# A change to a kernel

A Trainium2 kernel in Tile. Each change is traced through the code before it is run; then its result is given, and at the end why.

## The inputs

From the reference program:

~~~python
D_MODEL = 1024
BATCH = 1
SEQ = 1024
DEPTH = 1
DEC_BATCH = 8
DEC_SEQ = 16
PAST_LEN = 1024
CHUNK = 64
Q_BLOCK = 128
D_MIX = D_MODEL
HEAD_DIM = 64
SB_HEADS = D_MIX // (4 * HEAD_DIM)
SB_WIDTH = SB_HEADS * HEAD_DIM
FOX_HEADS = D_MIX // (4 * HEAD_DIM)
FOX_WIDTH = FOX_HEADS * HEAD_DIM
SSD_INNER = D_MIX - SB_WIDTH - FOX_WIDTH
SSD_HEAD_DIM = 64
SSD_HEADS = SSD_INNER // SSD_HEAD_DIM
SSD_GROUPS = 2
SSD_HEADS_PER_GROUP = SSD_HEADS // SSD_GROUPS
SSD_STATE = 128
SSD_CONV = 4
SSD_CHUNK = CHUNK
CONV_DIM = SSD_INNER + 2 * SSD_GROUPS * SSD_STATE
IN_SIZES = (SB_WIDTH, SB_WIDTH, SB_WIDTH, FOX_WIDTH, FOX_WIDTH, FOX_WIDTH, FOX_HEADS, SSD_INNER, CONV_DIM, SSD_HEADS)
N_IN = 3 * SB_WIDTH + 3 * FOX_WIDTH + FOX_HEADS + SSD_INNER + CONV_DIM + SSD_HEADS
MEM_LEN = 256
X_HEADS = 4
X_HEAD_DIM = D_MODEL // X_HEADS
D_FF = ((8 * D_MODEL + 3 * 256 - 1) // (3 * 256)) * 256
EPS = 1e-6
kernel_name = 'hybrid_sb_ssd_fox_stream_step'
~~~

The reference program's inputs, by name, type and shape:

~~~text
x_prompt: float32 [1, 1024, 1024]
x_sample: float32 [8, 16, 1024]
cache_sb_k: float32 [1, 8, 1024, 4, 64]
cache_sb_v: float32 [1, 8, 1024, 4, 64]
cache_fox_k: float32 [1, 8, 1024, 4, 64]
cache_fox_v: float32 [1, 8, 1024, 4, 64]
cache_fox_logf: float32 [1, 8, 1024, 4]
state_ssm: float32 [1, 8, 8, 64, 128]
state_conv: float32 [1, 8, 3, 1024]
cache_mem_k: float32 [1, 8, 256, 4, 256]
cache_mem_v: float32 [1, 8, 256, 4, 256]
mem_prompt: float32 [1, 256, 1024]
norm_mix_g: float32 [1, 1024]
w_in: float32 [1, 1024, 3084]
fox_b_f: float32 [1, 4]
conv_w: float32 [1, 4, 1024]
conv_b: float32 [1, 1024]
dt_bias: float32 [1, 8]
a_log: float32 [1, 8]
d_skip: float32 [1, 8]
ssd_norm_g: float32 [1, 512]
w_out: float32 [1, 1024, 1024]
norm_x_g: float32 [1, 1024]
mem_norm_g: float32 [1, 1024]
wq_x: float32 [1, 1024, 1024]
wk_x: float32 [1, 1024, 1024]
wv_x: float32 [1, 1024, 1024]
wo_x: float32 [1, 1024, 1024]
norm_ffn_g: float32 [1, 1024]
w_gate: float32 [1, 1024, 2816]
w_up: float32 [1, 1024, 2816]
w_down: float32 [1, 2816, 1024]
final_norm_g: float32 [1024]
~~~

## The kernel

This version passes the check below. Parts that the changes do not touch are left out, as marked.

~~~python
from contextlib import ExitStack, nullcontext
import concourse.bass as bass
import concourse.tile as tile
from concourse import mybir
from concourse.masks import make_identity
from concourse._compat import with_exitstack
F32 = mybir.dt.float32
F32R = mybir.dt.float32r
I32 = mybir.dt.int32
AF = mybir.ActivationFunctionType
ALU = mybir.AluOpType
AX = mybir.AxisListType.X
PSUM = bass.MemoryType.PSUM
DRAM = bass.MemoryType.DRAM
P = 128
D = 1024
KT = D // P
SEQ = 1024
DEC_B = 8
DEC_S = 16
PAST = 1024
T = SEQ + DEC_B * DEC_S
NBLK = T // P
CW = 384
GW = (256, 320)
GB = (0, 4, 9)
HT = T // 2
NCH = T // CW
DFF = 2816
NFT = DFF // P
EPS = 1e-6
NEG = -float(2.0 ** 100)
QS = 0.125
# ... lines 34 to 40 left out
GROUP = 4000
PIECE = 256
NL, NR = 3, 19
# ... lines 44 to 51 left out
C_SQ, C_SK, C_SV, C_FQ, C_FK, C_FV, C_Z, C_XBC, C_DT = 0, 256, 512, 768, 1024, 1280, 1540, 2052, 3076
def f32(x):
    return x.bitcast(F32)
@with_exitstack
def tile_hybrid_step(ctx: ExitStack, tc: tile.TileContext, a: dict):
    nc = tc.nc
    ACT, DVE, POOL, PE, SP = nc.scalar, nc.vector, nc.gpsimd, nc.tensor, nc.sync
    cst = ctx.enter_context(tc.tile_pool(name="cst", bufs=1))
    sm = ctx.enter_context(tc.tile_pool(name="sm", bufs=12))
    left, right, over, acts = (ctx.enter_context(ExitStack()) for _ in range(4))
# ... lines 62 to 68 left out
    ring = over.enter_context(tc.tile_pool(name="ring", bufs=3, side="right"))
# ... lines 70 to 72 left out
    pso = ctx.enter_context(tc.tile_pool(name="pso", bufs=PO_, space=PSUM))
# ... lines 74 to 76 left out
    def f_pool(name, bufs, side="left"):
        return tc.tile_pool(name=name, bufs=bufs, side=side, reuse_waits="tile")
# ... lines 79 to 81 left out
        return wsp.tile([P, T], dt, tag="ws", name="ws")
# ... lines 83 to 90 left out
    def pd():
        return ps_t(psd, "d")
    def pS():
        return ps_t(pss, "s")
    def pT():
        return ps_t(pst, "t")
    o_all = ps_t(pso, "o")
# ... lines 98 to 103 left out
    def pool_tt(out, in0, in1, op):
        for a0, a1 in pieces_of(out.shape[1]):
            POOL.tensor_tensor(out=out[:, a0:a1], in0=in0[:, a0:a1], in1=in1[:, a0:a1], op=op)
    def small(n, dt=F32):
        return sm.tile([P, 16], dt, tag="sm", name="sm")[:, :n]
    xm = act_t(F32)
    for i in range(2):
        SP.dma_start(out=xm[:, i * D:(i + 1) * D], in_=a["mem_prompt"][0, i * P:(i + 1) * P, :])
    rows = xc_t()
    for i, g in enumerate(("norm_mix_g", "norm_x_g", "norm_ffn_g", "mem_norm_g", "conv_b")):
        SP.dma_start(out=rows[8 * i:8 * i + 8, :P], in_=a[g][0].rearrange("(k p) -> k p", p=P))
    SP.dma_start(out=rows[40:72, :P], in_=a["conv_w"][0].rearrange("i (k p) -> (i k) p", p=P))
# ... lines 116 to 118 left out
        SP.dma_start(out=first_raw[-1].rearrange("p (k n) -> p k n", n=512),
                     in_=a["wk_x"][0][k0 * P:(k0 + 2) * P, 0:512].rearrange("(k p) n -> p k n", p=P))
# ... lines 121 to 124 left out
    mhalf = cst.tile([P, 1], F32, name="mhalf")
# ... lines 126 to 131 left out
        POOL.affine_select(out=t0[:, :P], in_=t0[:, :P], compare_op=op, fill=NEG, base=0,
                           pattern=[[-1, P]], channel_multiplier=1)
# ... lines 134 to 159 left out
        DVE.tensor_tensor(out=quad, in0=quad, in1=fold.unsqueeze(1).to_broadcast([P, 2, 16]), op=ALU.mult)
# ... lines 161 to 174 left out
        DVE.tensor_tensor(out=base[:, 96:128], in0=base[:, 224:256], in1=base[:, 256:288], op=ALU.max)
# ... lines 176 to 204 left out
    h_sc = dram([T, D], F32, "hsc")
    hid_sc = dram([NFT, P, T], F32, "hidsc")
    def rstd_of(ss, n, inv):
        v, r, t, r2 = small(n), small(n), small(n), small(n)
        POOL.tensor_scalar(v, ss, inv, EPS, ALU.mult, ALU.add)
        POOL.tensor_tensor(out=r, in0=v, in1=mhalf.to_broadcast([P, n]), op=ALU.pow)
        DVE.scalar_tensor_tensor(t, r, -0.5, r, ALU.mult, ALU.mult)
        DVE.tensor_tensor(out=t, in0=t, in1=v, op=ALU.mult)
        DVE.scalar_tensor_tensor(r2, t, 1.5, r, ALU.add, ALU.mult)
        return r2
    def norm_T(xs, g, hl, width, inplace=None):
        n = len(xs)
        xn = xs if inplace is not None else [ws_t() for _ in range(n)]
        ss = small(n)
        for i in range(n):
            ACT.activation(inplace if inplace is not None else xn[i][:, :D], xs[i], AF.Square,
                           accum_out=ss[:, i:i + 1])
# ... lines 222 to 225 left out
        hi, lo = hl()
# ... lines 227 to 234 left out
    def act_pair(width=CW):
        hi, lo = act_t(), act_t()
# ... lines 237 to 240 left out
    def split_into(hi, lo, raw, eng=POOL):
# ... lines 242 to 246 left out
    def split_unit(raw, n):
        hi, lo = unit_pair()
# ... lines 249 to 252 left out
    def w_unit(srcs, k0, nk, raw=None, pair=None, eng=POOL):
# ... lines 254 to 264 left out
        hi, lo = pair or unit_pair()
        for i, r in enumerate(raws):
            sl = slice(i * nk_ * n, (i + 1) * nk_ * n)
# ... lines 268 to 270 left out
    def mm3(out, ah, al, bh, bl, start, stop):
        PE.matmul(out, ah, bh, start=start, stop=False)
        PE.matmul(out, ah, bl, start=False, stop=False)
        PE.matmul(out, al, bh, start=False, stop=stop)
    def together(emits):
        with tc.high_priority(GROUP):
            first = emits[0]()
# ... lines 278 to 314 left out
    def x_rows(blk, c0=0, n=D):
# ... lines 316 to 333 left out
        DVE.tensor_tensor(out=y, in0=y, in1=t, op=ALU.mult)
        DVE.tensor_tensor(out=q, in0=y, in1=y, op=ALU.mult)
# ... lines 336 to 345 left out
        for _ in g:
            pass
    def weave(main, fill, n, key=None):
        for _ in main:
# ... lines 350 to 354 left out
    def norm_in(c):
        xs = []
# ... lines 357 to 360 left out
        def hl():
# ... lines 362 to 364 left out
    def split(hi, lo, src, scale=None):
# ... lines 366 to 371 left out
    def consume_qk(i, nb, scale, pk=None, sk=None):
        def consume(c, ps):
            hl = [sg_t(F32R)[:, :CW] for _ in range(2)]
# ... lines 375 to 395 left out
    def proj_v(m, c0, pv, sv, extra=0):
# ... lines 397 to 412 left out
        for t, i, x0, x1 in ((qs, iq, 0, 1), (kh, ik, 0, 0), (kl, ik, 1, 1)):
# ... lines 414 to 416 left out
        SP.dma_start(out=vt, in_=v_sc[m][0:SEQ, h * 64:(h + 1) * 64].rearrange("(k p) d -> p k d", p=P))
# ... lines 418 to 420 left out
        for c0, w, emit in pieces:
# ... lines 422 to 433 left out
        for c0, w, fk in fkb:
            ACT.activation(sp[:, c0:c0 + w], fk, AF.Identity, bias=fq, scale=-1.0)
        for i, (c0, w, emit) in enumerate(pieces):
# ... lines 437 to 451 left out
            (DVE if e == "D" else POOL).tensor_scalar(s, s, mx[:, 5:6], None, ALU.mult)
        return sp
    def prompt_rows(m, qs, kh, kl, qb, fcb=None, fq=None):
# ... lines 455 to 457 left out
        for c0 in range(0, n, 512):
            w = min(512, n - c0)
            def emit(ps, c0=c0, w=w):
                q = qs[:, qb * P:(qb + 1) * P]
                last = c0 + w == n
# ... lines 463 to 470 left out
    def prompt_av(h, qp, w0, w1, vt, kt_row):
# ... lines 472 to 483 left out
        for k0 in range(0, nk // 2, 2):
            n = min(2, nk // 2 - k0)
            pfs = [weights_T(k0 + i) for i in range(n)]
            def one(i, j, start):
                last = k0 + i == nk // 2 - 1
                q_, sl = (slice(P, 256), slice(256, 384)) if last and j else (slice(0, 256), slice(j * 256, j * 256 + 256))
# ... lines 490 to 495 left out
        hl = sg_t(F32R).rearrange("p (x t) -> p x t", x=2)[0:64]
# ... lines 497 to 505 left out
        SP.dma_start(out=f32(mix_sc[kt_row, :, r0:r0 + 64, qp * 256:(qp + 1) * 256]).rearrange("x d t -> d x t"),
                     in_=f32(hl))
    def sg2_t(dt=F32):
        return ptp.tile([P, 256], dt, tag="so", name="so", bufs=4)
    def prompt_units(m, h, fcb_of=None):
# ... lines 511 to 515 left out
        def row(qb):
            load()
            qs, kh, kl, _ = env["st"]
# ... lines 519 to 550 left out
        SP.dma_start(out=a["p_fox_logf"][0, 0].rearrange("(k p) h -> p k h", p=P), in_=lf[:, 0:8, :])
        SP.dma_start(out=a["s_fox_logf"][0].rearrange("b q h -> (b q) h"), in_=lf[:, 8, :])
        lp, tri = sg_t(), sg_t()
        SP.dma_start(out=lp[:, :256], in_=a["cache_fox_logf"][0].rearrange("b (c k) h -> (b c) (k h)", k=64))
        triu, ones, before = (tri[:, i * P:(i + 1) * P] for i in range(3))
        POOL.memset(tri[:, :384], 1.0)
        POOL.affine_select(out=triu, in_=triu, compare_op=ALU.is_ge, fill=0.0, base=0, pattern=[[1, P]],
                           channel_multiplier=-1)
        b3 = before.rearrange("p (b t) -> p b t", t=16)
        POOL.affine_select(out=b3, in_=b3, compare_op=ALU.is_ge, fill=0.0, base=-1, pattern=[[16, 8], [1, 16]],
                           channel_multiplier=-1)
        POOL.affine_select(out=b3, in_=b3, compare_op=ALU.is_ge, fill=0.0, base=0, pattern=[[-16, 8], [0, 16]],
                           channel_multiplier=1)
# ... lines 564 to 573 left out
        for hf in range(2):
# ... lines 575 to 578 left out
        SP.dma_start(out=fc_sc, in_=fr[0:4, :SEQ])
# ... lines 580 to 585 left out
        for out, src in ((x8, lf[:, 8, :]), (t8, tot)):
# ... lines 587 to 593 left out
        DVE.tensor_tensor(out=lp[:, 256:512].rearrange("p (h k) -> p h k", h=4),
                          in0=lp[:, 256:512].rearrange("p (h k) -> p h k", h=4),
                          in1=tp[:, 0:4].unsqueeze(2).to_broadcast([P, 4, 64]), op=ALU.add)
# ... lines 597 to 599 left out
        DVE.tensor_tensor(out=n8, in0=n8, in1=tp[:32, 32:48], op=ALU.add)
        SP.dma_start(out=fs_sc.rearrange("h b (c k) -> (b c) h k", k=64),
                     in_=lp[:, 256:512].rearrange("p (h k) -> p h k", h=4))
        SP.dma_start(out=fn_sc, in_=n8)
        yield
        y8 = sg2_t()
        DVE.tensor_tensor(out=y8[0:32, :P].rearrange("p (b t) -> p b t", t=DEC_S),
                          in0=n8.unsqueeze(1).to_broadcast([32, 8, DEC_S]),
                          in1=bmask32.unsqueeze(2).to_broadcast([32, 8, DEC_S]), op=ALU.mult)
# ... lines 609 to 614 left out
        SP.dma_start(out=t[:, :SEQ], in_=fc_sc[h:h + 1, :].to_broadcast([P, SEQ]))
# ... lines 616 to 656 left out
        SP.dma_start(out=sct, in_=a["state_conv"][0].rearrange("b i c -> (b i) c"))
# ... lines 658 to 666 left out
        def f(blk, ps):
            t, zt = sg2_t(), sg_t()
            gate(zt[:, :256], ps[:, :256], t, 0.5)
            SP.dma_start(out=z_sc[blk * P:(blk + 1) * P, n * 256:(n + 1) * 256], in_=zt[:, :256])
            if n == 0:
                DVE.tensor_tensor(out=dts[:, blk, :], in0=ps[:, 256:264], in1=hb[:, 4:12], op=ALU.add)
# ... lines 673 to 679 left out
    def mem_proj(xm, aux):
        mh, ml = act_pair(256)
        drain(norm_T([xm[:, i * D:(i + 1) * D] for i in range(2)], g_mem, lambda: (mh, ml), 256, xm[:, 2 * D:]))
# ... lines 683 to 685 left out
        for n, (w, j, k0, sc, out) in enumerate(work):
# ... lines 687 to 692 left out
            for i in range(2):
                for k in range(2):
                    sl = slice(i * P, (i + 1) * P)
# ... lines 696 to 703 left out
    def decode_units(m):
        ck = (a["cache_sb_k"], a["cache_fox_k"])[m][0].rearrange("b k h d -> b k (h d)")
        cv = (a["cache_sb_v"], a["cache_fox_v"])[m][0].rearrange("b k h d -> b k (h d)")
# ... lines 707 to 764 left out
        def av(p, w, hold):
# ... lines 766 to 785 left out
            for hf in range(2):
                raws = []
                for b2 in range(2):
                    raw = ring.tile([P, 1056], F32, tag=("wh", "wl")[b2], name="vr")
# ... lines 790 to 804 left out
            hl = sg2_t(F32R)[:, :128].rearrange("p (n x t) -> p n x t", n=2, x=2)
# ... lines 806 to 810 left out
    def ssd_gen():
# ... lines 812 to 821 left out
        SP.dma_start(out=gB, in_=a["ssd_norm_g"].to_broadcast([P, 512]))
        ACT.activation(gB, gB, AF.Copy, scale=0.5)
        POOL.memset(sc[:, 1024:1544], 1.0)
        POOL.affine_select(out=triu, in_=triu, compare_op=ALU.is_ge, fill=0.0, base=0, pattern=[[1, P]],
                           channel_multiplier=-1)
        bt3 = btri.rearrange("p (b t) -> p b t", t=DEC_S)
        bo3 = bones.rearrange("p (b t) -> p b t", t=DEC_S)
        POOL.affine_select(out=bt3, in_=bt3, compare_op=ALU.is_ge, fill=0.0, base=0,
                           pattern=[[DEC_S, DEC_B], [1, DEC_S]], channel_multiplier=-1)
        POOL.affine_select(out=bt3, in_=bt3, compare_op=ALU.is_ge, fill=0.0, base=0,
                           pattern=[[-DEC_S, DEC_B], [0, DEC_S]], channel_multiplier=1)
# ... lines 833 to 839 left out
        DVE.tensor_tensor(out=av.rearrange(d3, h=8), in0=dts,
                          in1=negA.unsqueeze(1).to_broadcast([P, NBLK, 8]), op=ALU.mult)
# ... lines 842 to 852 left out
        DVE.tensor_tensor(out=te, in0=ps[:, 128:200], in1=acum, op=ALU.subtract)
# ... lines 854 to 858 left out
        at = sg2_t()
        DVE.tensor_copy(at[:72, :P], ps[:72, :P])
        SP.dma_start(out=ac_sc, in_=at[:72, :P])
# ... lines 862 to 885 left out
        def prepare(i, A, B):
            xT, br, zt, Bn, cb, xn, xd, xe, xD = views(A, B)
            hs = slice(8 * i, 8 * i + 8)
# ... lines 889 to 918 left out
                (DVE if CBE[g] == "D" else POOL).tensor_tensor(out=b3, in0=b3, in1=cb[:, g * P:(g + 1) * P].unsqueeze(1).to_broadcast([P, 4, P]),
                                  op=ALU.mult)
        def states(i, A, B, t1):
            xT, br, zt, Bn, cb, xn, xd, xe, xD = views(A, B)
            hs = slice(8 * i, 8 * i + 8)
# ... lines 924 to 935 left out
            else:
                hs_, cps = [], []
                for g, t in enumerate(st8):
# ... lines 939 to 941 left out
                    cv = bass.AP(cp.tensor, cp.offset, [list(cp.ap[0]), [144, 8], [1, 16]])
# ... lines 943 to 946 left out
                for hf in range(2):
# ... lines 948 to 955 left out
                    for b in range(4):
# ... lines 957 to 960 left out
                        h0 = sg_t()
                        ACT.copy(h0, tp)
                        for g in range(2):
                            PE.matmul(yo[:, g * 256:(g + 1) * 256], cps[g][:, bb * P:(bb + 1) * P],
                                      h0[:, g * 256:(g + 1) * 256], start=bb == 0 and g == 0, stop=bb == 7,
                                      skip_group_check=True)
# ... lines 967 to 980 left out
        def outputs(i, A, B, t1):
# ... lines 982 to 988 left out
            ss = small(1)
# ... lines 990 to 992 left out
        def write(i, t1):
# ... lines 994 to 996 left out
            hi, lo = t1.bitcast(F32R), sg_t(F32R)
# ... lines 998 to 1001 left out
        order, last = [8, 0, 1, 2, 3, 4, 5, 6, 7], None
        A, nxt = load(order[0]), None
        B = act_t(F32)
# ... lines 1005 to 1012 left out
        for n, i in enumerate(order):
# ... lines 1014 to 1033 left out
            last = (i, t1)
            if n == 8:
                final.append(lambda: write(i, t1))
            if n < 8:
# ... lines 1038 to 1040 left out
                A, B = A1, B1
# ... lines 1042 to 1052 left out
    first = dense_T(w_in, uc, [(C_SQ, consume_qk(0, 0, QS)), (C_SQ + P, consume_qk(1, 1, QS)),
                               (C_SK, consume_qk(2, 0, None, p_k[0], s_k[0]))])
    drain(first)
    drain(dense_T(w_in, uc, [(C_SK + P, consume_qk(3, 1, None, p_k[0], s_k[0]))]))
    drain(proj_v(0, C_SV, p_v[0], s_v[0]))
    def fill_s():
# ... lines 1059 to 1065 left out
        for o in ORD:
            if o == "z1":
                for hd in range(4):
                    tc.keep_in_program_order(
                        SP.dma_start(out=fs4.rearrange("(b h) i k -> b h i k", h=4)[:, hd],
                                     in_=fs_sc[hd].unsqueeze(1).to_broadcast([DEC_B, 4, PAST])))
# ... lines 1072 to 1076 left out
            elif o == "dt":
# ... lines 1078 to 1081 left out
    def mixed(m, at, fc, nxt):
        heads = [prompt_units(m, h, fc) for h in range(4)]
        loads = [load for _, load in heads[1:]] + [nxt]
        out = []
        for h, (units, _) in enumerate(heads):
            for i, (rows, av) in enumerate(units):
                if i == 3 and loads[h]:
                    rows = [lambda f=rows[0], load=loads[h]: (load(), f())[1]] + rows[1:]
                out.append((rows, av))
        for i, u in reversed(list(enumerate(decode_units(m)))):
            out.insert(at[i], u)
        return out, heads[0][1]
    h = []
    def more_h(n):
        for b in range(len(h), min(len(h) + n, NBLK)):
            h.append(st_t(F32) if b < 8 else xc_t()[:, :D])
            SP.dma_start(out=h[b], in_=x_rows(b))
    u1, load1 = mixed(1, AT1, fcb_of, lambda: more_h(HN))
    u0, _ = mixed(0, AT0, None, load1)
# ... lines 1101 to 1108 left out
    acc = 0.0
    for k, _ in enumerate(pipeline(u0, LAG0, u1, LAG1)):
        acc += RATE[1] if done[0] else RATE[0]
        while acc >= 1.0:
            with hp("ssd" if done[0] else "dense"):
                next(fill, None)
            acc -= 1.0
    def add_rows(w, k0, rows, h, ahead=0):
        for j in range(2):
            units = [w_unit([(w, j * 512, 512)], k0 + k, 2) for k in (0, 2)]
            sl = slice(j * 512, (j + 1) * 512)
            ps = {}
            def half(blk, k0):
                if k0 == 0:
                    ps[blk] = (pd, pS)[blk % 2]()
                for k in (k0, k0 + 1):
                    hi, lo = rows(k, blk)
                    wh, wl = units[k // 2]
                    mm3(ps[blk], hi, lo, wh[:, k % 2, :], wl[:, k % 2, :], k == 0, k == 3)
                if k0:
                    DVE.tensor_tensor(out=h[blk][:, sl], in0=h[blk][:, sl], in1=ps.pop(blk), op=ALU.add)
            for blk in range(NBLK + ahead):
                if blk < NBLK:
                    half(blk, 0)
                    yield
                if blk >= ahead:
                    half(blk - ahead, 2)
                    yield
    def pair_of(t):
        return [t(F32R) for _ in range(2)]
    def finish_rows(w, k0, rows, h, homes, after, n):
        units = [[w_unit([(w, j * 512, 512)], k0 + k, 2, pair=pair and pair_of(pair), eng=eng)
                  for k, (pair, eng) in zip((0, 2), homes[2 * j:])] for j in range(2)]
        todo = []
        def behind():
            while todo:
                yield from todo.pop(0)
        run = iter(())
        for blk in range(NBLK):
            for j in range(2):
                ps = (pd, pS)[j]()
                for k in range(4):
                    hi, lo = rows(k, blk)
                    wh, wl = units[j][k // 2]
                    mm3(ps, hi, lo, wh[:, k % 2, :], wl[:, k % 2, :], k == 0, k == 3)
                sl = slice(j * 512, (j + 1) * 512)
                with tc.high_priority(100):
                    DVE.tensor_tensor(out=h[blk][:, sl], in0=h[blk][:, sl], in1=ps, op=ALU.add)
                for _ in range(n):
                    if next(run, 0) == 0:
                        run = behind()
            todo.append(after(blk))
        drain(run)
        drain(behind())
    def load_rows(src, k):
        out = []
        for x in range(2):
            t = ws_t(F32R) if x < 1 or k < 3 else act_t()[:, :T]
            out.append(t)
        for c0, c1 in ((0, T),) if k < SPL else ((0, SEQ), (SEQ, T)):
            for x in range(2):
                SP.dma_start(out=f32(out[x][:, c0:c1]), in_=f32(src[k, x, :, c0:c1]))
# ... lines 1171 to 1173 left out
    def load_chunk(t, src, c, k0, nk=4):
        for x in range(2):
            SP.dma_start(out=f32(t[:, x, 0:nk]),
                         in_=f32(src[k0:k0 + nk, x, :, c * CW:(c + 1) * CW]).rearrange("k p t -> p k t"))
# ... lines 1178 to 1185 left out
    for _ in range(12):
        next(ho, None)
    final[0]()
    ch = [chunk_t() for _ in range(NCH)]
    for c in range(NCH):
# ... lines 1191 to 1193 left out
    def normed_x(blk):
        def hl():
            uc.append(act_pair())
            return uc[-1]
        if blk % 3 == 2:
            yield from norm_T(h[blk - 2:blk + 1], g_x, hl, CW)
    finish_rows(a["w_out"][0], 4, chunk_rows(ch), h, [(None, POOL), (None, POOL), (ws_t, POOL), (xc_t, POOL)], normed_x, 2)
    for b in range(NBLK):
        SP.dma_start(out=h_sc[b * P:(b + 1) * P, :], in_=h[b])
# ... lines 1203 to 1207 left out
    def put_streams(x, src):
        dst = zq[:, x, :]
        dst = bass.AP(dst.tensor, dst.offset, [list(dst.ap[0]), [64, 4], [48, 2], [1, 16]])
        return dst, src.rearrange("p (i e t) -> p i e t", e=2, t=DEC_S)
    def x_query(hd, out):
        qh = [st_t() for _ in range(2)]
        ql = [st_t() for _ in range(2)]
        qs = sg2_t().rearrange("p (d t) -> p d t", d=2)
        out.extend((qh, ql, qs))
        def job(db):
            def consume(c, ps):
                n = CW if c < 2 else 256
                hi, lo, src = qh[db][:, c * CW:c * CW + n], ql[db][:, c * CW:c * CW + n], ps[:, :n]
                ACT.activation(hi, src, AF.Copy, scale=XQS)
                DVE.scalar_tensor_tensor(lo, src, XQS, f32(hi), ALU.mult, ALU.subtract)
# ... lines 1223 to 1227 left out
    def x_softmax(ps, n, pr):
        mx, su = small(2 * n), small(2 * n)
        DVE.tensor_reduce(out=mx[:, 0:n], in_=ps, op=ALU.max, axis=AX)
        DVE.tensor_scalar(mx[:, n:2 * n], mx[:, 0:n], -1.0, None, ALU.mult)
        for i in range(n):
            ACT.activation(pr[:, i * 256:(i + 1) * 256], ps[:, i, :], AF.Exp, bias=mx[:, n + i:n + i + 1],
                           accum_out=su[:, i:i + 1])
# ... lines 1235 to 1239 left out
    def x_mem(hd):
        mkn = sg_t().rearrange("p (m c) -> p m c", m=2)
        mv3 = sg_t().rearrange("p (m c) -> p m c", m=2)
        for t, src in ((mkn, mk_sc), (mv3, mv_sc)):
            SP.dma_start(out=t, in_=src[:, hd * 256:(hd + 1) * 256].rearrange("(m p) c -> p m c", p=P))
        kt = xcp.tile([P, 1056], F32R, tag="xc", name="kt")[:, :1024].rearrange("p (x d m) -> p x d m", x=2, d=2)
        vt = xcp.tile([P, 1056], F32R, tag="xc", name="vt")[:, :1024].rearrange("p (x m c) -> p x m c", x=2, m=2)
        tp = pT()
# ... lines 1248 to 1251 left out
        ACT.copy(kt[:, 0], tv)
        DVE.tensor_tensor(out=kt[:, 1], in0=tv, in1=f32(kt[:, 0]), op=ALU.subtract)
        ACT.copy(vt[:, 0], mv3)
        DVE.tensor_tensor(out=vt[:, 1], in0=mv3, in1=f32(vt[:, 0]), op=ALU.subtract)
        return kt, vt
    direct = []
    def x_out(hd, po, c0, n):
        if hd == 3:
            for db in range(2):
                for c in range(NCH):
                    b0, b1 = max(c0, c * CW), min(c0 + n, (c + 1) * CW)
                    if b0 < b1:
                        hi, lo = (direct[c][:, x, 2 + db, b0 - c * CW:b1 - c * CW] for x in range(2))
                        split(hi, lo, po[db][:, b0 - c0:b1 - c0])
            return
        hi, lo = pt_t()[:, :2 * n], pt_t()[:, :2 * n]
        for db in range(2):
            split(hi[:, db * n:(db + 1) * n], lo[:, db * n:(db + 1) * n], po[db])
        for x, src in enumerate((hi, lo)):
            SP.dma_start(out=f32(o_sc[2 * hd:2 * hd + 2, x, :, c0:c0 + n]).rearrange("k p t -> p k t"),
                         in_=f32(src).rearrange("p (k t) -> p k t", k=2))
    def x_prompt(hd, q):
        qh, ql, _ = q
        kt, vt = x_mem(hd)
        def scores(t):
            ps = pS()
            for i in range(2):
                sl = slice((2 * t + i) * P, (2 * t + i + 1) * P)
                for db in range(2):
                    mm3(ps[:, i * 256:(i + 1) * 256], qh[db][:, sl], ql[db][:, sl], kt[:, 0, db, :], kt[:, 1, db, :],
                        db == 0, db == 1)
            return x_softmax(ps.rearrange("p (i m) -> p i m", i=2), 2, pt_t(F32))
        def values(t, pr):
            tp = pT()
# ... lines 1286 to 1290 left out
            ACT.copy(ph, tp)
            DVE.tensor_tensor(out=pl, in0=tp, in1=f32(ph), op=ALU.subtract)
            po = [pO() for _ in range(2)]
            for db in range(2):
                for mb in range(2):
                    sl = slice(mb * 256, (mb + 1) * 256)
                    mm3(po[db], vt[:, 0, mb, db * P:(db + 1) * P],
                        vt[:, 1, mb, db * P:(db + 1) * P], ph[:, sl], pl[:, sl], mb == 0, mb == 1)
# ... lines 1299 to 1309 left out
    def x_sample(hd, q):
# ... lines 1311 to 1313 left out
        def mem_rows(src, b0):
            raw = ws_t()
            rv = raw[:, :1024].rearrange("p (b m c) -> p b m c", b=2, m=2)
            for b in range(2):
                SP.dma_start(out=rv[:, b], in_=src[(b0 + 2 * b) * 256:(b0 + 2 * b + 1) * 256, hd * 256:(hd + 1) * 256]
                             .rearrange("(m p) c -> p m c", p=P))
            return rv
        def products(ps, e, moving):
            together([lambda i=i, x=x, b=2 * i + e: PE.matmul(
                ps[32 * i:32 * i + 32, :256], zq[:, x, 32 * b:32 * b + 32], moving(i, x),
                start=e == 0 and x == 1, stop=e == 1 and x == 0) for x in (1, 0) for i in (3, 0, 1, 2)])
        ps = pS()
        for e in range(2):
            kfs = []
            for i0 in (0, 2):
                rv = mem_rows(cmk, 2 * i0 + e)
                kf = ring.tile([P, 1056], F32, tag=("wh", "wl")[i0 // 2], name="kf")
                for b in range(2):
                    tp = pT()
# ... lines 1333 to 1336 left out
                    (DVE.tensor_copy if b else ACT.copy)(kf[:, b * 512:(b + 1) * 512], tp)
                kfs.append(kf)
                if i0:
                    products(ps, e, lambda i, x: kfs[i // 2][:, i % 2 * 512 + x * 256:i % 2 * 512 + (x + 1) * 256])
                yield
        pr = x_softmax(ps[:, :256].rearrange("p (i m) -> p i m", i=1), 1, sg_t())
        tp = pT()
        for mb in range(2):
            PE.transpose(tp[:, mb * P:(mb + 1) * P], pr[:, mb * P:(mb + 1) * P], ident)
        for mb in range(2):
            (DVE.tensor_copy if mb else ACT.copy)(*put_streams(mb, tp[:, mb * P:(mb + 1) * P]))
        yield
        po = pS()
        for e in range(2):
            rvs = [mem_rows(cmv, e), mem_rows(cmv, 4 + e)]
            yield
            products(po, e, lambda i, x: rvs[i // 2][:, i % 2, x, :])
            yield
        on = sg_t()
        ACT.copy(on[:, :256], po[:, :256])
        tp = pT()
        for db in range(2):
            PE.transpose(tp[:, db * P:(db + 1) * P], on[:, db * P:(db + 1) * P], ident)
        x_out(hd, (tp[:, 0:P], tp[:, P:2 * P]), SEQ, P)
        yield
    def both(hd, q):
        p, smp = x_prompt(hd, q), x_sample(hd, q)
        for _ in range(10):
            with hp("xp"):
                next(p, None)
            with hp("xs"):
# ... lines 1368 to 1377 left out
    def reload_h(n):
        for b in range(len(h), n):
            h.append(st_t(F32) if b < 8 else xc_t()[:, :D])
            SP.dma_start(out=h[b], in_=h_sc[b * P:(b + 1) * P, :])
    acts.close()
    act0 = left.enter_context(f_pool("act0", 3))
    act1 = over.enter_context(f_pool("act1", 3, "right"))
    first = [chunk_t(act0) for _ in range(NCH)]
    direct.extend(chunk_t(act1) for _ in range(NCH))
    def loads():
        for c in range(NCH):
            load_chunk(first[c], o_sc, c, 0)
            yield
        for c in range(NCH):
            load_chunk(direct[c], o_sc, c, 4, 2)
            yield
        for b in range(4):
            reload_h(b + 1)
            yield
    smp, prm, ld = x_sample(3, q), x_prompt(3, q), loads()
    for _ in range(X0):
        next(smp, None)
    for n, _ in enumerate(prm):
        for _ in range(XS):
            next(smp, None)
        if n >= X1:
            for _ in range(XL):
                next(ld, None)
    drain(ld)
    reload_h(NBLK)
    ho = add_rows(a["wo_x"][0], 0, chunk_rows(first), h)
# ... lines 1409 to 1418 stand in the diff
    def slot(dt=F32):
        turn[0] += 1
        p, tag = slots[-1] if turn[0] % (NL + NR) < NR else slots[0]
        return p.tile([P, HT], dt, tag=tag, name=tag)
    n_raw, more_raw = [0], [False]
    def raw2_t():
        n_raw[0] += 1
        if more_raw[0] and n_raw[0] % 5 > 1:
            return up.tile([P, 2 * 2 * GW[1]], F32, tag="u", name="u")[:, :D]
        return rawp.tile([P, D], F32, tag="raw", name="raw")
    wg, wu, wd = a["w_gate"][0], a["w_up"][0], a["w_down"][0]
    def load_gu(kt):
        out = []
        for w in (wg, wu):
            t = raw2_t()
            SP.dma_start(out=t.rearrange("p (k n) -> p k n", n=P),
                         in_=w[:, kt * P:(kt + 1) * P].rearrange("(k p) n -> p k n", p=P))
            out += [t[:, 0:512], t[:, 512:1024]]
        return out
    def hi_lo(src, n, eng, pair=None):
        hi, lo = pair or (slot(F32R)[:, :n], slot(F32R)[:, :n])
        ACT.copy(hi, src)
        if eng is POOL:
            pool_tt(lo, src, f32(hi), ALU.subtract)
        else:
            eng.tensor_tensor(out=lo, in0=src, in1=f32(hi), op=ALU.subtract)
        return hi, lo
    def sub(out, x, y):
        DVE.tensor_tensor(out=out, in0=x, in1=y, op=ALU.subtract)
    def left_factors(kt, eng, pair=lambda: None):
        a11, a12, a21, a22 = load_gu(kt)
        yield hi_lo(a11, 512, eng, pair())
        yield hi_lo(a12, 512, eng, pair())
        s1 = slot()[:, :512]
        DVE.tensor_tensor(out=s1, in0=a21, in1=a22, op=ALU.add)
        sub(a21, a11, a21)
        sub(a11, s1, a11)
        yield hi_lo(a11, 512, eng, pair())
        yield hi_lo(s1, 512, eng, pair())
        yield hi_lo(a21, 512, eng, pair())
        yield hi_lo(a22, 512, eng, pair())
        sub(a12, a12, a11)
        yield hi_lo(a12, 512, eng, pair())
    B = {}
    def b_tiles(g):
        pool = bstack.enter_context(f_pool(f"bp{g}", 1))
        for two in (("11", "21"), ("T1",), ("T4", "22"), ("T2", "T3")):
            t = [pool.tile([P, len(two), 4, GW[g]], F32R, tag=f"b{two[0]}{x}{g}", name=f"b{two[0]}{x}{g}") for x in range(2)]
            B[two, g] = t
            for i, n in enumerate(two):
                B[n, g] = [x[:, i] for x in t]
    def transposed(b0, n, kps):
        u = up.tile([P, 2 * 2 * GW[1]], F32, tag="u", name="u")
        u = u[:, :len(kps) * n * 256].rearrange("p (j e q c) -> p j e q c", j=2, e=2, c=n * 64)
        ks = [(j, q, kp + 4 * j) for q, kp in enumerate(kps) for j in range(2)]
# ... lines 1474 to 1476 left out
        for o in range(0, n, 4):
            m = min(4, n - o)
            per = 4 // m
            for i in range(0, len(ks), per):
                tp = pT()
                for x, (j, q, k) in enumerate(ks[i:i + per]):
                    for b in range(m):
                        PE.transpose(tp[:, (x * m + b) * P:(x * m + b + 1) * P], h[b0 + o + b][:, k * P:(k + 1) * P], ident)
                for x, (j, q, k) in enumerate(ks[i:i + per]):
                    into(tp[:, x * m * P:(x + 1) * m * P], j, q, k, o, m)
        return u
    def right_factors(g, b0, n, kps, u):
        kk, cc = slice(kps[0], kps[-1] + 1), slice((b0 - GB[g]) * 64, (b0 - GB[g] + n) * 64)
        def put(two, src):
            hi, lo = (t[:, :, kk, cc] for t in B[two, g])
            ACT.copy(hi, src)
            sub(lo, src, f32(hi))
# ... lines 1494 to 1500 left out
        sub(u[:, 0], u[:, 1, 1:2].to_broadcast(list(u[:, 0].shape)), u[:, 0])
# ... lines 1502 to 1510 left out
    def scaled(blk):
        if blk in (1, 3, 5, 7, 8):
            xs = h[(blk - 1) // 2 * 2:blk + 1] if blk < 8 else h[8:]
            b0, n = blk + 1 - len(xs), len(xs)
            ss, s2 = small(n), small(2 * n)
            for i, x in enumerate(xs):
                SP.dma_start(out=h_sc[(b0 + i) * P:(b0 + i + 1) * P, :], in_=x)
                for j in range(2):
                    ACT.activation(raw_t()[:, :512], x[:, j * 512:(j + 1) * 512], AF.Square,
                                   accum_out=s2[:, j * n + i:j * n + i + 1])
            DVE.tensor_tensor(out=ss, in0=s2[:, 0:n], in1=s2[:, n:2 * n], op=ALU.add)
            r = rstd_of(ss, n, 1.0 / D)
            yield
            for i, x in enumerate(xs):
# ... lines 1525 to 1531 left out
        if blk == 5:
            for _ in range(4):
                ahead.append(next(now))
                yield
    finish_rows(a["wo_x"][0], 4, chunk_rows(direct), h, [(None, POOL), (xc_t, POOL), (None, POOL), (None, DVE)], scaled, 3)
    over.close()
# ... lines 1538 to 1540 left out
    us.append(transposed(4, 5, (3,)))
    ACOL = (0, 256)
    def gate_up(kt, groups, factor, banks, t, step):
        px, py, pz, pv = banks
        g1, g2, u1, u2 = t
        c0 = ACOL[groups[0]] if len(groups) == 1 else 0
        def at(x, g):
            return x[:, ACOL[g] - c0:ACOL[g] - c0 + GW[g]]
        def copy_of(out, ps, g):
            ACT.copy(at(out, g), ps[g][:, :GW[g]])
        def plus(out, x, ps, g, op=ALU.add):
            DVE.tensor_tensor(out=at(out, g), in0=at(x, g), in1=ps[g][:, :GW[g]], op=op)
        def hidden(e, gt, ut):
# ... lines 1554 to 1557 left out
            SP.dma_start(out=hid_sc[kt].rearrange("p (b e t) -> p e b t", e=2, t=64)[:, e, b0:b1],
                         in_=gt[:, :n].rearrange("p (b t) -> p b t", t=64))
        plan = [(px, "11", True, False, lambda g: copy_of(g1, px, g)),
# ... lines 1561 to 1563 left out
                (px, "T3", False, True, lambda g: (copy_of(u1, px, g), plus(u2, u1, pz, g))),
                (pv, "T4", True, True, lambda g: plus(u1, u1, pv, g, ALU.subtract)),
                (pz, "22", False, True, lambda g: plus(g2, g2, pz, g))]
        for i, (dst, n, start, stop, then) in enumerate(plan):
            ah, al = factor(i)
            for g in groups:
                bh, bl = B[n, g]
                for k in range(4):
                    ka = slice(k * P, (k + 1) * P)
                    for m, (x, y) in enumerate(((ah, bh), (ah, bl), (al, bh))):
                        PE.matmul(dst[g][:, :GW[g]], x[:, ka], y[:, k, :], start=start and k == 0 and m == 0,
                                  stop=stop and k == 3 and m == 2, skip_group_check=True)
                if then:
                    then(g)
            step(i)
            if i == 5:
                hidden(0, g1, u1)
        hidden(1, g2, u2)
    def lazy(made, gen):
        def factor(i):
            while len(made) <= i:
                made.append(next(gen))
            return made[i]
        return factor
    def quarter_tiles():
        t = tmp.tile([P, 4 * GW[0]], F32, tag="tmp", name="tmp")
        return [t[:, x * GW[0]:(x + 1) * GW[0]] for x in range(4)]
    def banks_of(a, b):
        return [[x, x] for x in (a(), b(), a(), b())]
    def rest():
        for kp in range(1, 4):
            yield from right_factors(1, 4, 5, (kp,), us[kp])
    rgt = rest()
    f1, f0, f2 = [], [], []
    def step0(i):
        if i % 2 == 0:
            next(rgt, None)
        if len(ahead) < 7:
# ... lines 1602 to 1608 stand in the diff
    def step1(i):
        next(rgt, None)
        if len(f1) < 7:
            f1.append(next(gen1))
    f1.extend(next(gen1) for _ in range(2))
    gate_up(1, [0], lazy(f1, gen1), banks_of(pd, pS), quarter_tiles(), step1)
    drain(rgt)
    more_raw[0] = True
    now = left_factors(0, POOL)
    gate_up(1, [1], lazy(f1, gen1), [[x, x] for x in (pT(), pT(), pT(), o_all)], [slot() for _ in range(4)],
            lambda i: f0.append(next(now)))
    now = left_factors(2, POOL)
    gate_up(0, [1], lazy(f0, None), banks_of(pd, pS), [slot() for _ in range(4)], lambda i: f2.append(next(now)))
    for kt in range(2, NFT):
        nxt, ahead = left_factors(kt + 1, POOL) if kt + 1 < NFT else iter(()), []
        gate_up(kt, [0, 1], lazy(f2, now), [[pd(), pd()], [pS(), pS()], [pT(), pT()], [pT(), o_all]],
# ... lines 1625 to 1703 stand in the diff
    ("p_fox_k", (1, 1, 1024, 4, 64)), ("p_fox_v", (1, 1, 1024, 4, 64)), ("p_fox_logf", (1, 1, 1024, 4)),
    ("p_ssm", (1, 1, 8, 64, 128)), ("p_conv", (1, 1, 3, 1024)),
    ("p_mem_k", (1, 1, 256, 4, 256)), ("p_mem_v", (1, 1, 256, 4, 256)),
    ("s_sb_k", (1, 8, 16, 4, 64)), ("s_sb_v", (1, 8, 16, 4, 64)),
    ("s_fox_k", (1, 8, 16, 4, 64)), ("s_fox_v", (1, 8, 16, 4, 64)), ("s_fox_logf", (1, 8, 16, 4)),
    ("s_ssm", (1, 8, 8, 64, 128)), ("s_conv", (1, 8, 3, 1024)),
]
def kernel(**inputs):
    import numpy as np
    import concourse.bacc as bacc
    from concourse.bass_utils import run_bass_kernel_spmd
    nc = bacc.Bacc("TRN2", target_bir_lowering=False, num_devices=1)
    arrays, aps = {}, {}
    for name, x in inputs.items():
        x = np.ascontiguousarray(x)
        arrays[name] = x
        aps[name] = nc.dram_tensor(name, x.shape, mybir.dt.from_np(x.dtype), kind="ExternalInput").ap()
    for name, shape in _OUTS:
        aps[name] = nc.dram_tensor(name, shape, F32, kind="ExternalOutput").ap()
    with tile.TileContext(nc, schedule_with_timeline_sim=True) as tc:
        tile_hybrid_step(tc, aps)
    r = run_bass_kernel_spmd(nc, [arrays], core_ids=[0])
    return tuple(r.results[0][name] for name, _ in _OUTS)
~~~

## The check

Each version is built for the chip and then run in the instruction-level simulator with its race detector on. The run must end, and the outputs must be finite and agree with the reference within bounds. A version can fail by a data race, a semaphore race, a deadlock, NaN or inf, wrong values, a read of memory that it has not written, or a refusal by the build. The simulator fills memory that was never written with NaN and refuses most reads of bytes that still belong to an earlier tile. Tile gives a tile its slot at its first write; tiles of one tag take their slots in the order in which the code first writes them, while other ready work may be reordered; a deadlock over slots is found when the kernel is built.

## Change 1, to the kernel above

~~~diff
--- before.py
+++ after.py
@@ -1409,10 +1409,11 @@
     weave(smp, ho, XH, "xh")
     drain(ho)
     left.close()
-    rawp = ctx.enter_context(f_pool("rawp", 2))
-    up = ctx.enter_context(f_pool("up", 3))
-    tmp = ctx.enter_context(f_pool("tmp", 1))
-    tlp = ctx.enter_context(f_pool("tlp", NL))
+    gstack, trs = (ctx.enter_context(ExitStack()) for _ in range(2))
+    rawp = gstack.enter_context(f_pool("rawp", 2))
+    up = gstack.enter_context(f_pool("up", 3))
+    tmp = gstack.enter_context(f_pool("tmp", 1))
+    tlp = gstack.enter_context(f_pool("tlp", NL))
     bstack = ctx.enter_context(ExitStack())
     slots = [(tlp, "tl")]
     turn = [0]
@@ -1602,7 +1603,7 @@
             ahead.append(next(now))
     gate_up(0, [0], lazy(ahead, now), banks_of(pd, pS), quarter_tiles(), step0)
     right.close()
-    trp = ctx.enter_context(f_pool("trp", NR, "right"))
+    trp = trs.enter_context(f_pool("trp", NR, "right"))
     slots.append((trp, "tr"))
     turn[0] = -1
     gen1 = left_factors(1, DVE)
@@ -1625,79 +1626,158 @@
                 [slot() for _ in range(4)], lambda i: ahead.extend([x for x in [next(nxt, None)] if x]))
         now, f2 = nxt, ahead
     bstack.close()
-    fin = ctx.enter_context(f_pool("fin", 1))
+    gstack.close()
+    trs.close()
+    HALF = [slice(j * 512, (j + 1) * 512) for j in range(2)]
+    NST = NFT // 2
+    wrp, arp, spp, wfp, afp, fin = (ctx.enter_context(f_pool(n, b)) for n, b in (
+        ("wrp", 2), ("arp", 2), ("spp", 2), ("wfp", 2), ("afp", 6), ("fin", 1)))
     gF = fin.tile([P, D], F32, tag="gF", name="gF")
     def load_late(out, src):
         tc.keep_in_program_order(SP.dma_start(out=out, in_=src))
-    banks = [pd, pd, pS, pS, pT, pT, pT, lambda: o_all]
-    HALF = [slice(j * 512, (j + 1) * 512) for j in range(2)]
-    def store_rows(b, j0, j1, y):
-        cl = slice(j0 * 512, j1 * 512)
+    def split_to(hi, lo, src):
+        ACT.copy(hi, src)
+        DVE.tensor_tensor(out=lo, in0=src, in1=f32(hi), op=ALU.subtract)
+    def blocks8(pool, tag):
+        t = pool.tile([P, 2048], F32, tag=tag, name=tag)
+        return t, lambda i, n=1: t[:, 256 * i:256 * (i + n)]
+    def down_right(j, s, whole):
+        t, at = blocks8(wrp, "dw")
+        SP.dma_start(out=t[:, 0:1024].rearrange("p (k c) -> p k c", k=2),
+                     in_=wd[2 * j * P:(2 * j + 2) * P, HALF[s]].rearrange("(k p) c -> p k c", p=P))
+        hi, lo = ([wfp.tile([P, 1024], F32R, tag=f"w{x}{i}", name=f"w{x}{i}") for i in range(2)] for x in "hl")
+        o = 0 if whole else 256
+        split_to(hi[0][:, o:], lo[0][:, o:], t[:, o:1024])
+        DVE.tensor_tensor(out=at(4, 2).rearrange("p (i c) -> p i c", i=2), in0=at(0).unsqueeze(1).to_broadcast([P, 2, 256]),
+                          in1=at(1, 2).rearrange("p (i c) -> p i c", i=2), op=ALU.subtract)
+        (POOL if whole else DVE).tensor_tensor(out=at(6), in0=at(2), in1=at(4), op=ALU.subtract)
+        POOL.tensor_tensor(out=at(7), in0=at(3), in1=at(6), op=ALU.subtract)
+        split_to(hi[1], lo[1], t[:, 1024:])
+        return [[x[i // 4][:, i % 4 * 256:i % 4 * 256 + 256] for i in range(8)] for x in (hi, lo)]
+    def down_left(j, g):
+        t, at = blocks8(arp, "da")
+        SP.dma_start(out=t[:, 0:1024].rearrange("p (k c) -> p k c", k=2),
+                     in_=hid_sc[2 * j:2 * j + 2, :, HALF[g]].rearrange("k p c -> p k c"))
+        for o, x, y, op in ((5, 0, 2, ALU.add), (4, 0, 1, ALU.subtract), (6, 5, 1, ALU.subtract), (7, 3, 6, ALU.subtract)):
+            POOL.tensor_tensor(out=at(o), in0=at(x), in1=at(y), op=op)
+        hi, lo = (afp.tile([P, 1792], F32R, tag=f"a{x}", name=f"a{x}") for x in "hl")
+        split_to(hi, lo, t[:, 256:])
+        return [[None] + [x[:, 256 * i:256 * i + 256] for i in range(7)] for x in (hi, lo)]
+    def down_sample(j):
+        t = spp.tile([P, 256], F32, tag="sr", name="sr")
+        SP.dma_start(out=t.rearrange("p (k c) -> p k c", k=2),
+                     in_=hid_sc[2 * j:2 * j + 2, :, SEQ:T].rearrange("k p c -> p k c"))
+        hi, lo = (spp.tile([P, 256], F32R, tag=f"s{x}", name=f"s{x}") for x in "hl")
+        split_to(hi, lo, t)
+        return hi, lo
+    PRODUCTS = ((1, 1, 2, 0), (3, 3, 0, 1), (7, 2, 0, 0), (2, 7, 1, 1), (5, 4, 1, 0), (6, 6, 2, 1), (4, 5, 3, 0))
+    def store_rows(b, c0, c1, y):
+        cl = slice(c0, c1)
         dst = a["y_prompt"][0, b * P:(b + 1) * P, cl] if b < 8 else a["y_sample"].rearrange("b q d -> (b q) d")[:, cl]
         SP.dma_start(out=dst, in_=y[:, cl])
-    def finish(b, x, acc):
-        for j in range(2):
-            DVE.tensor_tensor(out=x[:, HALF[j]], in0=x[:, HALF[j]], in1=acc[j], op=ALU.add)
-        y = fin.tile([P, D], F32, tag="y", name="y", bufs=4)
+    x, var = {}, {}
+    def squares(b, s):
         ss = small(1)
-        ACT.activation(y, x, AF.Square, accum_out=ss)
-        r = rstd_of(ss, 1, 1.0 / D)
-        DVE.scalar_tensor_tensor(y, x, r, gF, ALU.mult, ALU.mult)
-        store_rows(b, 0, 2, y)
-    def finish_by_halves(b, x):
-        y = fin.tile([P, D], F32, tag="y", name="y", bufs=4)
-        v, r, t, r2 = small(2), small(1), small(1), small(1)
-        def half(j, acc):
-            ss = small(1)
-            DVE.tensor_tensor(out=x[:, HALF[j]], in0=x[:, HALF[j]], in1=acc, op=ALU.add)
-            ACT.activation(y[:, HALF[j]], x[:, HALF[j]], AF.Square, accum_out=ss)
-            if j == 0:
-                DVE.tensor_scalar(v[:, 0:1], ss, 1.0 / D, EPS, ALU.mult, ALU.add)
-                return
-            DVE.scalar_tensor_tensor(v[:, 1:2], ss, 1.0 / D, v[:, 0:1], ALU.mult, ALU.add)
-            POOL.tensor_tensor(out=r, in0=v[:, 1:2], in1=mhalf, op=ALU.pow)
-            DVE.scalar_tensor_tensor(t, r, -0.5, r, ALU.mult, ALU.mult)
-            DVE.tensor_tensor(out=t, in0=t, in1=v[:, 1:2], op=ALU.mult)
-            DVE.scalar_tensor_tensor(r2, t, 1.5, r, ALU.add, ALU.mult)
-            for q in range(2):
-                DVE.scalar_tensor_tensor(y[:, HALF[q]], x[:, HALF[q]], r2, gF[:, HALF[q]], ALU.mult, ALU.mult)
-                store_rows(b, q, q + 1, y)
-        return half
-    def products(ops, i, j, first, last):
-        hh, hl, ws = ops
-        mm3(acc[i][j], hh[:, i * P:(i + 1) * P], hl[:, i * P:(i + 1) * P], *ws[j], first, last)
-    for c in range(NCH):
-        acc = [[banks[(6 * c + 2 * i + j) % 8]() for j in range(2)] for i in range(3)]
-        held, n_held = [], 3 if c == NCH - 1 else 0
-        for f in range(NFT):
-            raw, hid = raw2_t(), slot()[:, :CW]
-            SP.dma_start(out=hid, in_=hid_sc[f][:, c * CW:(c + 1) * CW])
-            SP.dma_start(out=raw, in_=wd[f * P:(f + 1) * P, :])
-            if f == 8:
-                if c == 0:
+        ACT.activation(fin.tile([P, 512], F32, tag="junk", name="junk", bufs=2), x[b][:, HALF[s]], AF.Square, accum_out=ss)
+        if b not in var:
+            var[b] = fin.tile([P, 2], F32, tag="var", name="var", bufs=9)
+            DVE.tensor_scalar(var[b][:, 0:1], ss, 1.0 / D, EPS, ALU.mult, ALU.add)
+        else:
+            DVE.scalar_tensor_tensor(var[b][:, 1:2], ss, 1.0 / D, var[b][:, 0:1], ALU.mult, ALU.add)
+    def scale_rows(b):
+        v = var[b][:, 1:2]
+        r, t, r2 = small(1), small(1), small(1)
+        POOL.tensor_tensor(out=r, in0=v, in1=mhalf, op=ALU.pow)
+        DVE.scalar_tensor_tensor(t, r, -0.5, r, ALU.mult, ALU.mult)
+        DVE.tensor_tensor(out=t, in0=t, in1=v, op=ALU.mult)
+        DVE.scalar_tensor_tensor(r2, t, 1.5, r, ALU.add, ALU.mult)
+        for sl in HALF:
+            DVE.scalar_tensor_tensor(x[b][:, sl], x[b][:, sl], r2, gF[:, sl], ALU.mult, ALU.mult)
+            store_rows(b, sl.start, sl.stop, x[b])
+    def combine(g, s, p, acc):
+        x0, x1 = (x[4 * g + 2 * r + p][:, HALF[s]] for r in range(2))
+        w, u2, u3 = (fin.tile([P, n], F32, tag=t, name=t, bufs=2) for t, n in (("cw", 512), ("cu", 256), ("cv", 256)))
+        DVE.tensor_tensor(out=x1, in0=x1, in1=acc[0], op=ALU.add)
+        ACT.copy(w[:, 256:], acc[2][:, 0:256])
+        DVE.tensor_tensor(out=u2, in0=w[:, 256:], in1=acc[2][:, 256:], op=ALU.add)
+        DVE.tensor_tensor(out=w[:, 0:256], in0=u2, in1=acc[1][:, 0:256], op=ALU.add)
+        DVE.tensor_tensor(out=x0, in0=x0, in1=acc[1], op=ALU.add)
+        DVE.tensor_tensor(out=u3, in0=u2, in1=acc[3][:, 0:256], op=ALU.add)
+        pool_tt(x1, x1, w, ALU.add)
+        for h0 in (0, 256):
+            POOL.tensor_tensor(out=x0[:, h0:h0 + 256], in0=x0[:, h0:h0 + 256], in1=u3, op=ALU.add)
+    def down_pass(g, s, steps, left, sample, after, held):
+        acc = [[f() for f in fs] for fs in ((pS, pS, pd, pd), (pT, pT, pT, lambda: o_all))]
+        opened = set()
+        def mms(n, out, p, b, ah, al, bh, bl, last):
+            for m, (l, r) in enumerate(((ah, bh), (ah, bl), (al, bh))):
+                PE.matmul(out, l, r, start=m == 0 and (p, b) not in opened, stop=last and m == 2, skip_group_check=True)
+                opened.add((p, b))
+        def product(n, ops, i, p):
+            ia, ib, b, hf = PRODUCTS[i]
+            (ah, al), (bh, bl) = ops[:2]
+            sl = slice(p * P, (p + 1) * P)
+            mms(n, acc[p][b][:, 256 * hf:256 * hf + 256], p, b, ah[ia][:, sl], al[ia][:, sl], bh[ib], bl[ib], n == NST - 1)
+        def sample_rows(n, ops):
+            (bh, bl), (sh, sl_) = ops[1:]
+            for k in range(2):
+                for hf in range(2):
+                    sl = slice(k * P, (k + 1) * P)
+                    mms(n, acc[hf][3][:, 256:], hf, 3, sh[:, sl], sl_[:, sl], bh[2 * k + hf], bl[2 * k + hf],
+                        n == NST - 1 and k == 1)
+        keep = []
+        for n, j in enumerate(steps):
+            if j not in left:
+                left[j] = down_left(j, g)
+            ops = (left[j], down_right(j, s, sample), down_sample(j) if sample else None)
+            after(n)
+            if n >= NST - held:
+                keep.append((n, ops))
+                continue
+            for i in range(7):
+                for p in range(2):
+                    product(n, ops, i, p)
+                if i == 2 and sample:
+                    sample_rows(n, ops)
+        if sample:
+            for hf in range(2):
+                xs = x[8][:, 512 * s + 256 * hf:512 * s + 256 * hf + 256]
+                DVE.tensor_tensor(out=xs, in0=xs, in1=acc[hf][3][:, 256:], op=ALU.add)
+        for p in range(2):
+            for i in (0, 5, 6, 4, 3, 1, 2):
+                for n, ops in keep:
+                    product(n, ops, i, p)
+            combine(g, s, p, acc[p])
+            if keep:
+                for r in range(2):
+                    squares(4 * g + 2 * r + p, s)
+                for r in range(2):
+                    scale_rows(4 * g + 2 * r + p)
+    todo = []
+    def rows_of(g, n):
+        def after(k):
+            if k == n:
+                for b in [4 * g + i for i in range(4)] + [8] * (g == 0):
+                    x[b] = fin.tile([P, D], F32, tag="h", name="h", bufs=6)
+                    load_late(x[b], h_sc[b * P:(b + 1) * P, :])
+                if g == 0:
                     load_late(gF, a["final_norm_g"].unsqueeze(0).to_broadcast([P, D]))
-                hs = [fin.tile([P, D], F32, tag="h", name="h", bufs=6) for _ in range(3)]
-                for i in range(3):
-                    load_late(hs[i], h_sc[(3 * c + i) * P:(3 * c + i + 1) * P, :])
-            hh, hl = hi_lo(hid, CW, DVE)
-            ops = (hh, hl, [hi_lo(raw[:, j * 512:(j + 1) * 512], 512, DVE) for j in range(2)])
-            if f >= NFT - n_held:
-                held.append(ops)
-                continue
-            for i in range(3):
-                for j in range(2):
-                    products(ops, i, j, f == 0, f == NFT - 1)
-        if not held:
-            for i in range(3):
-                finish(3 * c + i, hs[i], acc[i])
-            continue
-        for i in range(3):
-            half = finish_by_halves(3 * c + i, hs[i])
-            for j in range(2):
-                for n, ops in enumerate(held):
-                    products(ops, i, j, False, n == n_held - 1)
-                with tc.high_priority(GROUP) if i == 2 else nullcontext():
-                    half(j, acc[i][j])
+            elif todo and k % 2 == 0:
+                todo.pop(0)()
+        return after
+    def drop(left, steps):
+        return {j: left[j] for j in steps}
+    straight = list(range(NST))
+    mixed_order = [5, 6, 0, 7, 1, 8, 2, 9, 3, 10, 4]
+    for g, (s0, s1) in enumerate(((0, 1), (1, 0))):
+        left = {}
+        down_pass(g, s0, straight, left, True, rows_of(g, 5), 0)
+        todo.extend([lambda b=4 * g + i: squares(b, s0) for i in range(4)] + [lambda: squares(8, g)])
+        if g == 1:
+            todo.append(lambda: scale_rows(8))
+        down_pass(g, s1, mixed_order, drop(left, range(5, NST)), False, rows_of(g, -1), 2 if g else 0)
+        if g == 0:
+            todo.extend([lambda b=i: (squares(b, 1), scale_rows(b)) for i in range(4)])
 _OUTS = [
     ("y_prompt", (1, 1024, 1024)), ("y_sample", (8, 16, 1024)),
     ("p_sb_k", (1, 1, 1024, 4, 64)), ("p_sb_v", (1, 1, 1024, 4, 64)),
~~~

### Trace

1. The hunks, in order.
- Hunk 1: `rawp`, `up`, `tmp`, `tlp` move onto the new `gstack`; `trs` is created.
- Hunk 2: `trp` (right side, 19 slots) moves onto `trs`.
- Hunk 3: `gstack` and `trs` close; new pools `wrp` 2, `arp` 2, `spp` 2, `wfp` 2, `afp` 6, `fin` 1. The down projection becomes a seven-product scheme over all 8 PSUM banks, in four passes (g, s). New tags: `dw`, `da`, `wh0/1`, `wl0/1`, `ah`, `al`, `sr/sh/sl`, `h` (6), `var` (9), `junk`, `cw/cu/cv`.

2. Pool order. `bstack` is entered after the `gstack` pools and closes first; `trp` is alone on the right. `slot` and `raw2_t` are not used after the closes. The order is stack-like.

3. Space per partition, in KiB: `wrp` 2×8=16; `arp` 16; `spp` 3×2×1=6; `wfp` 4×2×4=32; `afp` 2×6×7=84; `fin`: gF 4, h 24, junk 4, cw 4, cu 2, cv 2, var under 1. Total about 195. Freed: rawp 8, up 15, tmp 4, tlp 6.75, trp 42.75, and the B tiles, 2×7×4×4×(256+320) bytes = 126 KiB, together 202.5. These were all live at once in `gate_up`, so 195 fits with 7 KiB to spare.

4. Algebra. A blocks: 0=A11 (k0, tokens 0:256), 1=A21, 2=A12, 3=A22, 5=A11+A12, 4=A11−A21, 6=A11+A12−A21, 7=A22−a6. `t[:, 256:]` puts block i at list index i; index 0 is never used in `PRODUCTS`. B blocks: 0=B11, 1=B12, 2=B21, 3=B22, 4=B11−B12, 5=B11−B21, 6=B21−b4, 7=B22−b6. Products: acc2L=a1·b1, acc0R=a3·b3, acc0L=a7·b2, acc1R=a2·b7, acc1L=a5·b4, acc2R=a6·b6, acc3L=a4·b5. In `combine`, u2=acc2L+acc2R.
- C22 = acc0R+acc2L = A22B22+A21B12, correct.
- C21 = acc0L+u2+acc1L: the B21 terms give A22, the B11 terms give −a6+a5=A21, the B12 terms give a6+A21−a5=0. Correct.
- C11 = acc1L+u2+acc3L: B11 gives a5−a6+a4=A11, B21 gives a6−a4=A12, B12 gives 0. Correct.
- C12 = acc1R+u3: B22 gives A12; B11 gives A12−a6+a4=0; B21 gives −A12+a6−a4=0; B12 gives −A12+a6+A21=A11. Correct.
Rows: r selects the token half, p the 128 tokens inside it, block `4g+2r+p`. `hid_sc` is stored in `(b e t)` order; the lines that choose b0, b1 are left out.

5. Unwritten bytes. With `whole` False, `hi[0][:, :256]` stays unwritten. Index 0 of B is read only in `sample_rows` (`bh[2*k+hf]`), which runs when `sample` and hence `whole` is True. `at(0)` of the raw tile comes from the DMA. No stale read.

6. PSUM flags. `start` is true only for the first matmul in each (p, b). The Trainium skill, PSUM — Partial Sum Buffer, states that a first matmul clears the written-bits of the whole bank, and that a later group on disjoint columns then overwrites. Bank 0: i=1 starts the right half, i=2 overwrites the left. Bank 3 in a sample pass: `sample_rows` after i=2 opens it, and i=6 overwrites the left. All outputs span 128 partitions. Each DVE op in `combine` has one PSUM input, and the POOL ops touch only x, w and u3 in SBUF. `o_all` is one tile throughout, so Tile tracks its reads and writes across passes.

7. `afp` slots, 6 per tag. In the straight pass j=0..10 allocate in order; j=6 takes the slot of j=0, freed after step 0. Tiles 5..10 are kept and fill all 6 slots. Can the mixed pass allocate? The order is 5, 6, 0, 7, 1, 8, 2, 9, 3, 10, 4: tile 0 needs 5 done (n=0), tile 1 needs 6, tile 2 needs 7, tile 3 needs 0. With held=2, steps 10 and 4 stay live, using 2 `wfp` slots and 2 `afp` slots. Their products come after both are made, and `wfp` has 2 slots per tag, enough for both, so nothing cycles.

8. `h` slots, 6. In g=0, at k=5, x0..x3 and x8 take five slots. x8 lives until `scale_rows(8)` in the last pass. `todo` after the first pass holds 5 entries; `rows_of(0,-1)` pops at k=0,2,4,6,8, which empties it. After g=0 it holds 4 entries, squares plus `scale_rows` for b=0..3. In g=1's first pass they pop at k=0 (b0), 2 (b1), 4 (b2), 6 (b3). At k=5, x4 takes the free sixth slot; x5, x6, x7 need x0, x1, x2 released. Their last readers, the stores in `scale_rows`, were traced at k=0, 2, 4, before the loads. b3 is not needed, because 6−2 (x8, x3)=4 slots suffice. No load on SP waits on a store traced after it.

9. `todo` in the last pass. It holds squares 4..7, squares(8,1) and `scale_rows(8)`, six entries, and pops happen at k=0,2,4,6,8,10, also six; `after(n)` runs before the `held` test, so k=10 pops. Do the lambdas bind late? `lambda: squares(8, g)` is popped in the same g: g=0 gives half 0, matching s0=0, and g=1 gives half 1, matching s0=1. `s0` is likewise read within its own iteration. Sample rows get s=0 in g=0 and s=1 in g=1, so both halves are added before their squares.

10. Variance. The first `squares(b)` writes `var[b][:,0:1]`, the second writes `[:,1:2]`, and `scale_rows` reads the second afterwards. For g=1, squares with s0=1 pop at k=0..6; `squares(b, s=0)` and `scale_rows` follow `combine`. Nine `var` tiles have nine slots. The Newton step matches the removed code. `gF` is loaded at g=0, k=5, and first read in g=1. `small` tiles are short-lived against 12 slots.

11. Stop flags with held steps. `last` is `n == NST-1`, and keep runs n=9 then n=10 per product, so the stop comes last in each half. In sample passes held=0, so the add into x8 follows all 11 steps and x8's load. The hi/lo splits use ACT and DVE into F32R tiles, as `hi_lo` does. POOL writes only F32 tiles.

12. PSUM slots across passes. Each pass takes 2 pS, 2 pd and 3 pT tiles, the same set that `gate_up` holds at once. The next pass's first write needs the release from `combine`, whose reads depend only on earlier work. In the last pass p=0's `combine` reads banks other than those p=1 writes.

13. Weighing. The algebra, flags, slots and space all close. The riskiest new access is the load of x5..x7 into `h` slots at k=5 of g=1, closed by `todo.pop(0)()` at k=0, 2, 4 with `bufs=6`. The extra rounding from the sums is likely small. The forecast is a pass.

Verdict before the run: it passes the check (chance of passing: 80 in 100).

### Result

The version passed the check. It also gave the right result on a Trainium2 chip.

## Why change 1 passed

A near version deadlocked:

~~~text
DeadlockException: Deadlock detected!
Tile wh0_21029 (needed by I-21033, InstTensorCopy from kernel.py::1639) is waiting for a slot of tag 'wh0' (without tag= or offset=, a tile's tag is its name) of pool 'wfp' (bufs=2); all of that tag's slots are held by wh0_20989, wh0_21006.
Tile wh1_21030 (needed by I-21038, InstTensorCopy from kernel.py::1639) is waiting for a slot of tag 'wh1' (without tag= or offset=, a tile's tag is its name) of pool 'wfp' (bufs=2); all of that tag's slots are held by wh1_20990, wh1_21007.
If the tiles on a line above must be live at the same time, raise bufs= for their tag or give some of them another tag.
[cut]
~~~

From that version to this one:

~~~diff
--- before.py
+++ after.py
@@ -1681,5 +1681,5 @@
         ACT.activation(fin.tile([P, 512], F32, tag="junk", name="junk", bufs=2), x[b][:, HALF[s]], AF.Square, accum_out=ss)
         if b not in var:
-            var[b] = small(2)
+            var[b] = fin.tile([P, 2], F32, tag="var", name="var", bufs=9)
             DVE.tensor_scalar(var[b][:, 0:1], ss, 1.0 / D, EPS, ALU.mult, ALU.add)
         else:
@@ -1776,5 +1776,5 @@
         if g == 1:
             todo.append(lambda: scale_rows(8))
-        down_pass(g, s1, mixed_order, drop(left, range(5, NST)), False, rows_of(g, -1), 3 if g else 0)
+        down_pass(g, s1, mixed_order, drop(left, range(5, NST)), False, rows_of(g, -1), 2 if g else 0)
         if g == 0:
             todo.extend([lambda b=i: (squares(b, 1), scale_rows(b)) for i in range(4)])
~~~

Only the last `down_pass` holds steps back. Each step calls `down_right`, which makes one tile each of `wh0`, `wh1`, `wl0`, `wl1` in `wfp`, and `("wfp", 2)` gives each tag two slots. For `n >= NST - held` the step's tiles go into `keep`, and their products are written only after the loop, step inside product: `for n, ops in keep: product(n, ops, i, p)`. All held steps' tiles must therefore be live together.

With `2 if g else 0` the held steps are n=9 and n=10 (j=10 and 4): two tiles per tag, two slots. With `3 if g else 0` they are n=8, 9, 10. The tile of n=10 needs the slot of n=8, whose last reader is a matmul of p=1, written after the matmuls of n=10 for p=0. Two TensorE instructions on one bank of one PSUM tile get queue order from Tile, and into `acc[1][0]` product i=2 of n=8 is written after product i=1 of n=10, which needs the new `wh0` tile, so neither side moves. The near version's message shows this: `wh0_21029` waits while `wh0_20989` and `wh0_21006` hold both slots, likely those of n=8 and n=9, and `wh1` likewise. The other line that differs moves `var` from the `sm` tag of `small` to its own tag in `fin`; the printed lines of the message do not name `sm`, and that line does not touch `wfp`.

The rule comes from the message and the code: tiles of one tag that are live at once must not exceed `bufs`. The removed code held three steps, drawn from `slot()` with 3+19 slots.

The trace in hindsight. Step 7 decided it: "steps 10 and 4 stay live, using 2 `wfp` slots" is the count that the near version broke with three held steps. Step 8 closed the `h` slots and step 6 the PSUM flags.

No step that the forecast rests on is found false. Two details are off: step 1 lists `fin` and the tag `h` as new, though the removed lines already had both with the same `bufs`, and step 7 pairs tile 2 with 7 and tile 3 with 0, though 0 is done before 7, so tile 2 needs only 0.

Step 4's token mapping rested on the left-out lines that choose `b0`, `b1` in `hidden`. Step 12's slot counts for `pS`, `pd`, `pT` rested on `gate_up`, since those pools are not printed. Step 3 inferred the fit from the freed space. Step 13's remark on rounding was an estimate. The passing run settles all four, and the run on the chip confirms the values.

To carry over. When a change defers the matmuls of the last steps of a loop and interleaves them, count for each pool tag that those steps allocate how many tiles are live together, and compare that count with the tag's `bufs`.
